# Host-side packing of the small parameters into one load, and a reordered start-up of the sample rows, the first RMS and the first modulation units

A Trainium2 kernel in raw Bass, reviewed for correctness before it was run.

## The reference

~~~python
import math, functools
import jax, jax.numpy as jnp
from jax import lax
import numpy as np
D_MODEL = 2048
BATCH = 1
SEQ = 256
DEPTH = 1
DEC_BATCH = 8
DEC_SEQ = 8
PAST_LEN = 2048
PAGE_SIZE = 128
MIX_WIDTH = D_MODEL
LRU_WIDTH = MIX_WIDTH // 2
LRU_HEADS = 8
LRU_BLOCK = LRU_WIDTH // LRU_HEADS
CONV_W = 4
LRU_C = 8.0
ATTN_WIDTH = MIX_WIDTH - LRU_WIDTH
HEAD_DIM = 128
N_HEADS = ATTN_WIDTH // HEAD_DIM
N_KV_HEADS = 2
GROUP = N_HEADS // N_KV_HEADS
WINDOW = 128
ROPE_THETA = 10000.0
D_FF = 5504
N_MOD = 9
EPS = 1e-6
NEG = -1e30
IN_SPLITS = (LRU_WIDTH, 2 * LRU_WIDTH, 2 * LRU_WIDTH + N_HEADS * HEAD_DIM,
             2 * LRU_WIDTH + (N_HEADS + N_KV_HEADS) * HEAD_DIM)
IN_COLS = 2 * LRU_WIDTH + (N_HEADS + 2 * N_KV_HEADS) * HEAD_DIM
kernel_name = 'hymba_rglru_swa_macaron_step'
def _rmsnorm(x, g):
    xf = x.astype(jnp.float32)
    y = xf * lax.rsqrt(jnp.mean(xf * xf, axis=-1, keepdims=True) + EPS) * g.astype(jnp.float32)
    return y.astype(x.dtype)
def _swiglu(h, wg, wu, wd):
    return (jax.nn.silu(h @ wg) * (h @ wu)) @ wd
def _rope(x, pos):
    half = HEAD_DIM // 2
    inv = ROPE_THETA ** (-jnp.arange(half, dtype=jnp.float32) / half)
    ang = pos.astype(jnp.float32)[:, None] * inv[None, :]
    shape = (pos.shape[0],) + (1,) * (x.ndim - 3) + (half,)
    cos = jnp.cos(ang).reshape(shape)
    sin = jnp.sin(ang).reshape(shape)
    xf = x.astype(jnp.float32)
    x1, x2 = xf[..., :half], xf[..., half:]
    return jnp.concatenate([x1 * cos - x2 * sin, x2 * cos + x1 * sin], axis=-1).astype(x.dtype)
def _causal_conv(xb, buf, w, b):
    S = xb.shape[1]
    full = jnp.concatenate([buf.astype(xb.dtype), xb], axis=1)
    y = b
    for j in range(CONV_W):
        y = y + full[:, j:j + S] * w[j]
    return y, full[:, -(CONV_W - 1):]
def _combine(left, right):
    a1, b1 = left
    a2, b2 = right
    return a1 * a2, a2 * b1 + b2
def _rg_lru(xc, h0, w_a, b_a, w_x, b_x, lam):
    B, S, C = xc.shape
    xh = xc.reshape(B, S, LRU_HEADS, LRU_BLOCK)
    r = jax.nn.sigmoid(jnp.einsum('bshi,hij->bshj', xh, w_a) + b_a).reshape(B, S, C)
    gi = jax.nn.sigmoid(jnp.einsum('bshi,hij->bshj', xh, w_x) + b_x).reshape(B, S, C)
    log_a = -LRU_C * r.astype(jnp.float32) * jax.nn.softplus(-lam.astype(jnp.float32))
    a = jnp.exp(log_a)
    u = jnp.sqrt(-jnp.expm1(2.0 * log_a)) * (gi * xc).astype(jnp.float32)
    a_cum, h_cum = lax.associative_scan(_combine, (a, u), axis=1)
    h = a_cum * h0.astype(jnp.float32)[:, None, :] + h_cum
    return h.astype(xc.dtype), h[:, -1]
def _sink_attention(q, k, v, mask, sinks):
    s = jnp.einsum('...qkgd,...skd->...kgqs', q, k).astype(jnp.float32) * (HEAD_DIM ** -0.5)
    s = jnp.where(mask, s, NEG)
    sink = sinks.astype(jnp.float32).reshape(N_KV_HEADS, GROUP, 1, 1)
    m = jnp.maximum(jnp.max(s, axis=-1, keepdims=True), sink)
    p = jnp.exp(s - m)
    probs = p / (jnp.sum(p, axis=-1, keepdims=True) + jnp.exp(sink - m))
    return jnp.einsum('...kgqs,...skd->...qkgd', probs.astype(v.dtype), v)
def _attend_prompt(q, k, v, sinks):
    B, S = q.shape[0], q.shape[1]
    nb = S // WINDOW
    qb = q.reshape(B, nb, WINDOW, N_KV_HEADS, GROUP, HEAD_DIM)
    kb = k.reshape(B, nb, WINDOW, N_KV_HEADS, HEAD_DIM)
    vb = v.reshape(B, nb, WINDOW, N_KV_HEADS, HEAD_DIM)
    def band(t):
        prev = jnp.concatenate([jnp.zeros_like(t[:, :1]), t[:, :-1]], axis=1)
        return jnp.concatenate([prev, t], axis=2)
    qpos = jnp.arange(S).reshape(nb, WINDOW, 1)
    kpos = ((jnp.arange(nb)[:, None] - 1) * WINDOW + jnp.arange(2 * WINDOW)[None, :])[:, None, :]
    mask = (kpos <= qpos) & (kpos >= qpos - WINDOW) & (kpos >= 0)
    out = _sink_attention(qb, band(kb), band(vb), mask[None, :, None, None], sinks)
    return out.reshape(B, S, ATTN_WIDTH), k[:, -WINDOW:], v[:, -WINDOW:]
def _attend_sample(q, k, v, sinks, cache_k, cache_v):
    B, S = q.shape[0], q.shape[1]
    k_all = jnp.concatenate([cache_k.astype(k.dtype), k], axis=1)
    v_all = jnp.concatenate([cache_v.astype(v.dtype), v], axis=1)
    qpos = PAST_LEN + jnp.arange(S)[:, None]
    kpos = PAST_LEN - WINDOW + jnp.arange(WINDOW + S)[None, :]
    mask = (kpos <= qpos) & (kpos >= qpos - WINDOW)
    out = _sink_attention(q, k_all, v_all, mask[None, None, None], sinks)
    return out.reshape(B, S, ATTN_WIDTH), k_all[:, -WINDOW:], v_all[:, -WINDOW:]
def _layer(x, c, conv_buf, h0, pos, attend, p):
    (ada_w, ada_b, g1, g2, g3, f1g, f1u, f1d, w_in, conv_w, conv_b, wa, ba, wx, bx,
     lam, sinks, w_out, f2g, f2u, f2d) = p
    B, S, _ = x.shape
    mod = (jax.nn.silu(c) @ ada_w + ada_b).reshape(B, N_MOD, 1, D_MODEL)
    sh1, sc1, gt1, sh2, sc2, gt2, sh3, sc3, gt3 = [mod[:, i] for i in range(N_MOD)]
    h = _rmsnorm(x, g1) * (1 + sc1) + sh1
    x = x + 0.5 * gt1 * _swiglu(h, f1g, f1u, f1d)
    h = _rmsnorm(x, g2) * (1 + sc2) + sh2
    xb, yb, q, k, v = jnp.split(h @ w_in, IN_SPLITS, axis=-1)
    xc, conv_new = _causal_conv(xb, conv_buf, conv_w, conv_b)
    hs, h_last = _rg_lru(xc, h0, wa, ba, wx, bx, lam)
    lru_out = hs * jax.nn.gelu(yb)
    q = _rope(q.reshape(B, S, N_KV_HEADS, GROUP, HEAD_DIM), pos)
    k = _rope(k.reshape(B, S, N_KV_HEADS, HEAD_DIM), pos)
    v = v.reshape(B, S, N_KV_HEADS, HEAD_DIM)
    attn_out, k_new, v_new = attend(q, k, v, sinks)
    x = x + gt2 * (jnp.concatenate([lru_out, attn_out], axis=-1) @ w_out)
    h = _rmsnorm(x, g3) * (1 + sc3) + sh3
    x = x + 0.5 * gt3 * _swiglu(h, f2g, f2u, f2d)
    return x, conv_new, h_last, k_new, v_new
def setup_inputs(seed: int = 0) -> dict:
    key = jax.random.key(seed)
    ks = iter(jax.random.split(key, 40))
    f32 = jnp.float32
    L = DEPTH
    def nrm(shape, scale):
        return jax.random.normal(next(ks), shape, f32) * scale
    u = jax.random.uniform(next(ks), (L, LRU_WIDTH), f32, 0.9, 0.999)
    return {
        'x_prompt': nrm((BATCH, SEQ, D_MODEL), 1.0),
        'x_sample': nrm((DEC_BATCH, DEC_SEQ, D_MODEL), 1.0),
        'c_prompt': nrm((BATCH, D_MODEL), 1.0),
        'c_sample': nrm((DEC_BATCH, D_MODEL), 1.0),
        'state_conv': nrm((L, DEC_BATCH, CONV_W - 1, LRU_WIDTH), 1.0),
        'state_lru': nrm((L, DEC_BATCH, LRU_WIDTH), 0.5),
        'cache_k_win': nrm((L, DEC_BATCH, WINDOW, N_KV_HEADS, HEAD_DIM), 1.0),
        'cache_v_win': nrm((L, DEC_BATCH, WINDOW, N_KV_HEADS, HEAD_DIM), 1.0),
        'ada_w': nrm((L, D_MODEL, N_MOD * D_MODEL), 0.5 * D_MODEL ** -0.5),
        'ada_b': nrm((L, N_MOD * D_MODEL), 0.02),
        'norm_ffn1': 1.0 + nrm((L, D_MODEL), 0.05),
        'norm_mix': 1.0 + nrm((L, D_MODEL), 0.05),
        'norm_ffn2': 1.0 + nrm((L, D_MODEL), 0.05),
        'ffn1_w_gate': nrm((L, D_MODEL, D_FF), D_MODEL ** -0.5),
        'ffn1_w_up': nrm((L, D_MODEL, D_FF), D_MODEL ** -0.5),
        'ffn1_w_down': nrm((L, D_FF, D_MODEL), D_FF ** -0.5),
        'w_in': nrm((L, D_MODEL, IN_COLS), D_MODEL ** -0.5),
        'conv_w': nrm((L, CONV_W, LRU_WIDTH), CONV_W ** -0.5),
        'conv_b': nrm((L, LRU_WIDTH), 0.02),
        'lru_w_a': nrm((L, LRU_HEADS, LRU_BLOCK, LRU_BLOCK), LRU_BLOCK ** -0.5),
        'lru_b_a': nrm((L, LRU_HEADS, LRU_BLOCK), 0.02),
        'lru_w_x': nrm((L, LRU_HEADS, LRU_BLOCK, LRU_BLOCK), LRU_BLOCK ** -0.5),
        'lru_b_x': nrm((L, LRU_HEADS, LRU_BLOCK), 0.02),
        'lru_lambda': jnp.log(u) - jnp.log1p(-u),
        'attn_sinks': nrm((L, N_HEADS), 1.0),
        'w_out': nrm((L, MIX_WIDTH, D_MODEL), MIX_WIDTH ** -0.5),
        'ffn2_w_gate': nrm((L, D_MODEL, D_FF), D_MODEL ** -0.5),
        'ffn2_w_up': nrm((L, D_MODEL, D_FF), D_MODEL ** -0.5),
        'ffn2_w_down': nrm((L, D_FF, D_MODEL), D_FF ** -0.5),
        'norm_final': 1.0 + nrm((D_MODEL,), 0.05),
    }
def reference(x_prompt, x_sample, c_prompt, c_sample, state_conv, state_lru, cache_k_win, cache_v_win,
              ada_w, ada_b, norm_ffn1, norm_mix, norm_ffn2, ffn1_w_gate, ffn1_w_up, ffn1_w_down,
              w_in, conv_w, conv_b, lru_w_a, lru_b_a, lru_w_x, lru_b_x, lru_lambda, attn_sinks,
              w_out, ffn2_w_gate, ffn2_w_up, ffn2_w_down, norm_final):
    Bp, Sp = x_prompt.shape[0], x_prompt.shape[1]
    pos_p = jnp.arange(Sp)
    pos_s = PAST_LEN + jnp.arange(x_sample.shape[1])
    xp, xs = x_prompt, x_sample
    conv_p, lru_p, k_p, v_p = [], [], [], []
    conv_s, lru_s, k_s, v_s = [], [], [], []
    for l in range(DEPTH):
        p = (ada_w[l], ada_b[l], norm_ffn1[l], norm_mix[l], norm_ffn2[l], ffn1_w_gate[l], ffn1_w_up[l],
             ffn1_w_down[l], w_in[l], conv_w[l], conv_b[l], lru_w_a[l], lru_b_a[l], lru_w_x[l], lru_b_x[l],
             lru_lambda[l], attn_sinks[l], w_out[l], ffn2_w_gate[l], ffn2_w_up[l], ffn2_w_down[l])
        zero_conv = jnp.zeros((Bp, CONV_W - 1, LRU_WIDTH), x_prompt.dtype)
        zero_h = jnp.zeros((Bp, LRU_WIDTH), jnp.float32)
        xp, cp, hp, kp, vp = _layer(xp, c_prompt, zero_conv, zero_h, pos_p, _attend_prompt, p)
        attend_s = functools.partial(_attend_sample, cache_k=cache_k_win[l], cache_v=cache_v_win[l])
        xs, cs, hs, kss, vss = _layer(xs, c_sample, state_conv[l], state_lru[l], pos_s, attend_s, p)
        conv_p.append(cp); lru_p.append(hp); k_p.append(kp); v_p.append(vp)
        conv_s.append(cs); lru_s.append(hs); k_s.append(kss); v_s.append(vss)
    y_prompt = _rmsnorm(xp, norm_final)
    y_sample = _rmsnorm(xs, norm_final)
    return (y_prompt, y_sample,
            jnp.stack(conv_p), jnp.stack(lru_p), jnp.stack(k_p), jnp.stack(v_p),
            jnp.stack(conv_s), jnp.stack(lru_s), jnp.stack(k_s), jnp.stack(v_s))
_drawn_inputs = setup_inputs
def setup_inputs(seed=0):
    import zlib
    import numpy as np
    out = dict(_drawn_inputs(seed))
    spreads = {}
    factors = {'norm_ffn1': 7.835, 'norm_ffn2': 7.506, 'lru_b_a': 8.0, 'lru_b_x': 8.0, 'attn_sinks': 8.0}
    for name, (base, spread) in spreads.items():
        noise = np.random.default_rng([zlib.crc32(name.encode()), seed]).standard_normal(out[name].shape)
        drawn = base * np.exp(spread * noise) if base else spread * noise
        out[name] = __import__('jax').numpy.asarray(drawn.astype(out[name].dtype))
    for name, factor in factors.items():
        out[name] = (out[name] * factor).astype(out[name].dtype)
    return out
~~~

## The kernel before

This version passed the check below.

Parts that the change does not touch are left out, as marked.

~~~python
from contextlib import ExitStack
import concourse.bass as bass
from concourse import mybir
ALU = mybir.AluOpType
ACT = mybir.ActivationFunctionType
AX = mybir.AxisListType
F32 = mybir.dt.float32
F32R = mybir.dt.float32r
P = 128
D = 2048
KB = D // P
SEQ = 256
NB = 8
DS = 8
SAMP = NB * DS
T = SEQ + SAMP
NC_ = NB + 1
D_FF = 5504
FB = D_FF // P
CB = 8
CHUNKS = FB // CB
TAIL = FB - CHUNKS * CB
LRU = 1024
LH = LRU // P
CONV = 4
NH = 8
NKV = 2
GRP = NH // NKV
WIN = 128
N_MOD = 9
EPS = 1e-6
SCALE = float(P) ** -0.5
GELU_C = 0.7978845608028654
PAST = 2048
RAW = 4
MODS = 8
SPLIT = 4
UNIT = 1024
HB = UNIT // P
ACC = 4
TU = 2 * TAIL * P
QUARTERS = 4
PASSES, E = 8, 2
# ... lines 44 to 47 left out
CH_U = CB * 4 + KB
CH_G = CB * 2 + KB
TAIL_U = TAIL * 4 + KB // 2
TAIL_G = TAIL * 2 + KB
U_MIX = U_F1 + CHUNKS * CH_U + TAIL_U
G_MIX = G_C1 + (CHUNKS - 1) * CH_G + TAIL_G
MIX_BLOCKS = 4 + NKV * (GRP + 2 * GRP)
U_OUT = U_MIX + 2 * MIX_BLOCKS
G_OUT = G_MIX + MIX_BLOCKS + 2 * LH
U_F2 = U_OUT + 2 * KB
G_F2 = G_OUT + KB
U_END = U_F2 + CHUNKS * CH_U + TAIL_U
ACT_FREED = 4 * LH
X_OUT = (CHUNKS + 1) * KB
X_F2 = X_OUT + KB
H_BASE = (0, KB, 3 * KB)
Q = KB // 4
IN_TURN = ((0, 0), (0, 1), (1, 0), (1, 1))
SIDE_BY_SIDE = ((0, 0), (1, 0), (0, 1), (1, 1))
X_MOVES = 10
WARM_UP, WARM_HEAD = 22, 10
EARLY = (11, 13)
SUMMED = (None, 0, KB - 1, 2 * KB - 2)
SET_UP = 2
def mixer_plan():
    order = [(24 + kv, "k", kv, 0) for kv in range(NKV)] + [(26 + kv, "v", kv, 0) for kv in range(NKV)]
    for kv in range(NKV):
        order += [(16 + GRP * kv + h, "q", kv, h) for h in range(GRP)]
        for h in range(GRP):
            order += [(GRP * kv + h, "x", kv, h), (LH + GRP * kv + h, "y", kv, h)]
    groups, gates, freed, by = [], {}, [], {"V": G_MIX, "A": 0}
    for _, kind, kv, h in order:
        groups.append(G_MIX + len(freed))
        of_head = {"x": h - 1 if h else None, "y": h if h == GRP - 1 else None}.get(kind)
        if of_head is not None:
            gates[GRP * kv + of_head] = G_MIX + len(freed) + 1
        for _ in range(3 if of_head is not None else 1):
            who = "A" if kind in "xy" else "V"
            by[who] += 1
            freed.append((who, by[who]))
    return [o[0] for o in order], [o[1:] for o in order], groups, gates, freed
MIX_ORDER, MIX_KIND, MIX_GROUP, GATE_GROUP, MIX_FREED = mixer_plan()
def act_count(kind, head):
# ... lines 91 to 94 left out
def tail_plan():
    order = [(0, 1, 2) if q % 2 == 0 else (1, 0, 2) for q in range(4)]
    places, by, done = {}, {"A": 0, "V": 0}, {}
    for q in range(4):
        for i, t in enumerate(order[q]):
            who = "A" if (3 * q + i) % 2 == 0 else "V"
            by[who] += 1
            done[q, t] = (who, by[who])
            places[q, t] = (4, 5, 6, 0, 1, 2, 3)[(3 * q + i) % 7]
    return order, places, done
Y_ORDER, Y_BANK, Y_DONE = tail_plan()
PRM_DMAS = 14
TOK_DMAS = 2 + 2 * NB
C_NORM, C_CW, C_CB, C_BA, C_BX, C_LAM, C_ADAB = 0, 64, 96, 104, 112, 120, 128
C_SCONV = C_ADAB + N_MOD * KB
C_SLRU = C_SCONV + NB * 3 * LH
N_PRM = C_SLRU + NB * LH
INS = ['x_prompt', 'x_sample', 'c_prompt', 'c_sample', 'state_conv', 'state_lru', 'cache_k_win', 'cache_v_win',
       'ada_units', 'ada_b', 'norm_ffn1', 'norm_mix', 'norm_ffn2', 'ffn1_gate_units', 'ffn1_up_units', 'ffn1_down_units',
       'ffn1_tail_units', 'in_units', 'conv_w', 'conv_b', 'lru_w_a', 'lru_b_a', 'lru_w_x', 'lru_b_x', 'lru_lambda', 'attn_sinks',
       'out_units', 'ffn2_gate_units', 'ffn2_up_units', 'ffn2_down_units', 'ffn2_tail_units', 'norm_final', 'identity', 'tables']
OUTS = [('y_prompt', (1, SEQ, D)), ('y_sample', (NB, DS, D)),
        ('conv_prompt', (1, 1, 3, LRU)), ('lru_prompt', (1, 1, LRU)),
        ('k_prompt', (1, 1, WIN, NKV, P)), ('v_prompt', (1, 1, WIN, NKV, P)),
        ('conv_sample', (1, NB, 3, LRU)), ('lru_sample', (1, NB, LRU)),
        ('k_sample', (1, NB, WIN, NKV, P)), ('v_sample', (1, NB, WIN, NKV, P))]
def build(nc, io):
    ctx = ExitStack()
    with ctx:
        def sb(name, shape, dt=F32):
            return ctx.enter_context(nc.sbuf_tensor(name, shape, dt))
        def sem(name):
            return ctx.enter_context(nc.semaphore(name))
# ... lines 128 to 132 left out
        with nc.sbuf_tensor("h_hi", [P, KB, T], F32R) as h_hi, nc.sbuf_tensor("h_lo", [P, KB, T], F32R) as h_lo:
            pass
        h_free = sb("h_free", [P, 2 * KB * T])
        mod = sb("mod", [P, N_MOD * KB, NC_])
        prm = sb("prm", [P, N_PRM])
        ident = sb("ident", [P, P])
        ones = sb("ones", [P, P])[:, :]
        c_t = sb("c_t", [P, KB, 32])
        small = sb("small", [P, 96])
        with nc.sbuf_tensor("a_hi", [P, CB, T], F32R) as a_hi, nc.sbuf_tensor("a_lo", [P, CB, T], F32R) as a_lo:
# ... lines 143 to 162 left out
        sum_sq, at = carve(at, T)
        diag, _ = carve(at, 3, P)
        sq, at = carve(at, 2, T)
        mod_raw_2, ffn_end = carve(at, MODS // 2, UNIT)
        part, _ = carve(0, 2, CB, T)
        prods = (prod, xn[:, 0:2, :], silu_g, prod)
        x_tok, _ = carve(0, 3, D)
        x_first, _ = carve(2 * CB * T, E, SEQ)
        c_tok, _ = carve(3 * D, D)
        prm_tok, _ = carve(ffn_end, 5, P)
        y_tok, _ = carve(0, 3, D)
        mix, at = carve(0, KB, T)
        k_t, at = carve(at, NKV, T)
        swapped, at = carve(at, T)
        ck_t, at = carve(at, NB, P)
        q_p, at = carve(at, GRP, SEQ)
        q_s, at = carve(at, NB, GRP, DS)
        tok, at = carve(at, 5, NKV, P)
        score, at = carve(at, 3 * P)
# ... lines 182 to 198 left out
        st, at = carve(at, 288)
        at = early = max(at, ffn_end)
        tables, at = carve(at, 2 * 3 * P + 4 + 2 * T)
        ck_tok, at = carve(at, NB, P)
        cv_tok, at = carve(at, NB, P)
# ... lines 204 to 209 left out
        st_rows = mod_raw_2[:, 0, 0:3 * P]
        mask_p = tables[:, 0:3 * P]
        mask_s = [tables[:, 3 * P + (P + SAMP) * b:3 * P + (P + SAMP) * (b + 1)] for b in range(2)]
        group_of = tables[:, 6 * P:6 * P + 4]
        cos = tables[:, 6 * P + 4:6 * P + 4 + T]
        sin = tables[:, 6 * P + 4 + T:6 * P + 4 + 2 * T]
        sinks = small[:, 0:8]
        sink_s = small[:, 8:10]
# ... lines 218 to 233 left out
        psum = ctx.enter_context(nc.psum_tensor("ps", [P, 8, 512], F32))
        acc = [psum[:, b, 0:T] for b in range(ACC)]
        B_MOD, B_MODT, B_NORM = 4, 6, 7
        B_SCORE, B_PT, B_TOK, B_O = 4, 5, 6, 7
        B_LAST = ACC - 1
# ... lines 239 to 243 left out
        lo_done = sem("lo_done")
        unit_done = sem("unit_done")
        dve_freed = sem("dve_freed")
        act_freed = sem("act_freed")
        c_in, prm_in, ident_in, tables_in = map(sem, ("c_in", "prm_in", "ident_in", "tables_in"))
        x_in = [sem(f"x_in{t}") for t in range(3)]
        ck_in, cv_in, gates_in, sinks_in = map(sem, ("ck_in", "cv_in", "gates_in", "sinks_in"))
        set_up = sem("set_up")
        prod_ready = sem("prod_ready")
        c_silu, c_turned, prm_turned, c_ready, prm_ready = map(sem, ("c_silu", "c_turned", "prm_turned", "c_ready", "prm_ready"))
        x_turned, x_moved = sem("x_turned"), sem("x_moved")
        first_squares, first_rms, first_root, diag_ready, root_spread = map(
            sem, ("first_squares", "first_rms", "first_root", "diag_ready", "root_spread"))
        all_scaled, pair_done, pool_prod = sem("all_scaled"), sem("pair_done"), sem("pool_prod")
        blank, first_scaled = sem("blank"), sem("first_scaled")
        mod_row_ready = sem("mod_row_ready")
        mod_turned = sem("mod_turned")
        mod_half = sem("mod_half")
        mod_done = sem("mod_done")
# ... lines 263 to 267 left out
        scale_ready = sem("scale_ready")
        xn_ready, h_hi_ready, h_ready = map(sem, ("xn_ready", "h_hi_ready", "h_ready"))
        samp_ready, samp_hi_ready, samp_lo_ready = map(sem, ("samp_ready", "samp_hi_ready", "samp_lo_ready"))
        silu_ready, a_hi_ready, a_ready = map(sem, ("silu_ready", "a_hi_ready", "a_ready"))
        swapped_ready, rope_done, tok_turned, tok_ready, tok_stored = map(
            sem, ("swapped_ready", "rope_done", "tok_turned", "tok_ready", "tok_stored"))
        ck_turned, ck_ready = sem("ck_turned"), sem("ck_ready")
        scored, masked, maxed, exp_done, probs_ready, pt_turned, pt_copied, o_ready, o_copied = map(
            sem, ("scored", "masked", "maxed", "exp_done", "probs_ready", "pt_turned", "pt_copied", "o_ready", "o_copied"))
        xc_ready, gates_ready, gate_acts, gel_z, gel_t, lru_done, state_saved = map(
            sem, ("xc_ready", "gates_ready", "gate_acts", "gel_z", "gel_t", "lru_done", "state_saved"))
        gelu_ready = sem("gelu_ready")
# ... lines 280 to 335 left out
        def _(sp):
# ... lines 337 to 347 left out
            def spare_load(n, group):
                row = (group * MODS + n) * P
                sp.dma_start(spare_slot(n, group), ada[row:row + P, :]).then_inc(spare_landed[group == 35], 16)
            def ffn(u0, layer, with_mod):
                gate, up, down, down_tail = (f"ffn{layer}_{part}_units" for part in ("gate", "up", "down", "tail"))
# ... lines 353 to 412 left out
            def head_unit(u):
# ... lines 414 to 416 left out
                else:
                    n = u - PASSES * 4
                    load(u, None, 'ffn1_down_units', n)
            sp.dma_start(ident[:, :], io['identity']).then_inc(ident_in, 16)
            for t in range(2):
                sp.dma_start(x_tok[:, t, :], io['x_prompt'][0, t * P:(t + 1) * P, :]).then_inc(x_in[t], 16)
            sp.dma_start(x_tok[0:SAMP, 2, :], io['x_sample'].rearrange("b s n -> (b s) n")).then_inc(x_in[2], 16)
            head_group(0, range(MODS))
            for u in range(3):
# ... lines 426 to 458 left out
            for i in range(4):
                for unit in range(8 * i, 8 * (i + 1)):
                    load(U_OUT + unit, None, 'out_units', unit)
                if i == 2:
                    sp.wait_ge(masked, 12)
# ... lines 464 to 485 left out
        def _(pe):
            mm = nc.tensor.matmul
            def turn(out, in_, n):
                return nc.tensor.transpose(out, in_, ident[0:n, 0:n])
            def arrive(u, turns):
# ... lines 491 to 494 left out
            def products(out, u, j, cols, col, r_hi, r_lo, first, last):
# ... lines 496 to 499 left out
                return mm(out, w_lo, r_hi, start=False, stop=last)
            def mod_unit(part, group):
                spare = isinstance(group, int) and group in (32, 35)
                if spare:
# ... lines 504 to 515 left out
            def mod_turn(group):
# ... lines 517 to 519 left out
                for j in range(2):
                    last = turn(psum[:, B_MODT, j * P:(j + 1) * P], mod_row[:, j * P:(j + 1) * P], P)
                last.then_inc(mod_turned, 1)
            def warm_up(b, times):
                for _ in range(times):
                    mm(psum[:, b, 0:P], ones, ones, start=True, stop=True)
            pe.wait_ge(set_up, SET_UP)
            warm_up(B_NORM, WARM_UP)
            def turn_c():
                pe.wait_ge(c_silu, 1)
                for k in range(KB):
                    last = turn(psum[:, 5, NC_ * k:NC_ * (k + 1)], c_tok[0:NC_, k * P:(k + 1) * P], NC_)
                last.then_inc(c_turned, 1)
            def turn_parameters():
                pe.wait_ge(prm_in, PRM_DMAS * 16)
                for k in range(4):
                    turn(psum[:, B_NORM, P * k:P * (k + 1)], prm_tok[:, k, :], P)
                turn(psum[:, B_MODT, 0:16], prm_tok[0:16, 4, :], 16).then_inc(prm_turned, 1)
            def turn_x(t, b):
                per, width = (4, P) if t < 2 else (8, SAMP)
                if t:
                    pe.wait_ge(x_moved, 4 * (t - 1) + b + 1)
                for m in range(per):
                    k = per * b + m
                    last = mm(psum[:, b, m * width:(m + 1) * width], x_tok[:, t, k * P:(k + 1) * P], ident[:, 0:width],
                              start=True, stop=True)
                last.then_inc(x_turned, 1)
            def spread_root():
                pe.wait_ge(diag_ready, 3)
                for t in range(3):
# ... lines 550 to 552 left out
            def sum_of_squares(n, group=None, between=None):
                pe.wait_ge(summed, SUMMED[n] + KB - 1)
                mm(psum[:, B_NORM, 0:T], ones, sum_sq, start=True, stop=False)
                ahead = 3 if n == 2 else 2
                for part in range(ahead):
                    mod_unit(part, group)
                pe.wait_ge(squared, (n - 1) * KB + KB)
                mm(psum[:, B_NORM, 0:T], ones, sq[:, (KB - 1) % 2, :], start=False, stop=True).then_inc(ms_ready, 1)
                for part in range(ahead, MODS):
                    mod_unit(part, group)
                between()
                for part in range(MODS - 2):
                    mod_unit(part, group + 1)
                mod_turn(group)
                for part in range(MODS - 2, MODS):
                    mod_unit(part, group + 1)
            pe.wait_ge(ident_in, 16)
            pe.wait_ge(x_in[0], 16)
            for b in range(4):
                turn_x(0, b)
            turn_c()
            pe.wait_ge(x_in[1], 16)
            for b in range(4):
                turn_x(1, b)
            pe.wait_ge(c_ready, 1)
            pe.wait_ge(blank, 1)
            pe.wait_ge(x_in[2], 16)
            turn_x(2, 0)
            mod_unit(0, 0)
            turn_x(2, 1)
            mod_unit(1, 0)
            mod_unit(2, 0)
            spread_root()
            mod_unit(3, 0)
            turn_parameters()
            for part in range(4, MODS):
                mod_unit(part, 0)
            pe.wait_ge(prm_ready, 1)
            mod_turn(0)
            warm_up(B_LAST, WARM_HEAD)
            def pass_unit(e, i):
                u = 4 * e + i
                g = G_F1 + 4 * u
                arrive(u, None)
                if u == 0:
                    pe.wait_ge(x_moved, X_MOVES)
                    pe.wait_ge(samp_lo_ready, 1)
                    order = [(j, m) for j in range(E) for m in range(4)]
                else:
                    order = [(j, m) for m in range(4) for j in range(E)]
                for n, (j, m) in enumerate(order):
                    k = E * e + j
                    if u == 0 or m == 0:
# ... lines 606 to 609 left out
                    if (j, m) == (E - 1, 0) and i == 2 and e < PASSES - 1:
                        for part in range(MODS):
                            mod_unit(part, e + 1)
                    if (j, m) == (E - 1, 1):
                        last.then_inc(pair_done, 1)
# ... lines 615 to 777 left out
            def token_major(kv):
# ... lines 779 to 787 left out
                turn(psum[0:SAMP, B_TOK, 3 * P:4 * P], v_t[:, kv, SEQ:T], P)
                turn(psum[0:SAMP, B_O, 0:P], k_t[:, kv, SEQ:T], P).then_inc(tok_turned, 1)
            def cached_keys(kv, half):
                pe.wait_ge(ck_in, 16 * (kv + 1))
# ... lines 792 to 912 left out
            def turn_states():
                pe.wait_ge(state_saved, LH)
                for t in range(2):
                    turn(psum[:, B_PT, t * P:(t + 1) * P], st[:, t * P:(t + 1) * P], P)
                turn(psum[0:32, B_PT, 2 * P:3 * P], st[:, 2 * P:2 * P + 32], P).then_inc(st_turned, 1)
            sum_of_squares(2, 34, turn_states)
            ffn(U_F2, G_F2, 3 * KB, FB, ACT_FREED, False)
# ... lines 920 to 950 left out
        def _(act):
# ... lines 952 to 963 left out
            def copy_mod():
                run(mod_row, psum[:, B_MOD, 0:256], ACT.Copy).then_inc(mod_row_ready, 1)
            act.dma_start(c_tok[0:1, :], io['c_prompt']).then_inc(c_in, 16)
            act.dma_start(c_tok[1:NC_, :], io['c_sample']).then_inc(c_in, 16)
            act.wait_ge(c_in, 32)
            run(c_tok[0:NC_, :], c_tok[0:NC_, :], ACT.Silu).then_inc(c_silu, 1)
            def square(m, n, ready, count):
                act.wait_ge(ready, count)
# ... lines 972 to 976 left out
            def rms(n):
                act.wait_ge(ms_ready, n)
                run(rms_t, psum[:, B_NORM, 0:T], ACT.Sqrt, bias=eps, scale=1.0 / D).then_inc(rms_ready, 1)
            def modulate(n, sh, first, end, u=None):
                for k in range(first, end):
# ... lines 982 to 1008 left out
            act.wait_ge(scale_ready, 1)
            act.wait_ge(first_scaled, 2)
            for k in range(E):
                run(h_hi[:, k, 0:SEQ], x_first[:, k, :], ACT.Identity, scale=mod[:, KB + k, 0:1],
# ... lines 1013 to 1331 left out
        def _(dve):
# ... lines 1333 to 1345 left out
            def add_mod(group):
                at = mod[:, bass.ds(group * 4, 4), :].rearrange("p (h c) n -> p h c n", c=2)
                bias = prm[:, bass.ds(group * 4 + C_ADAB, 4)].rearrange("p (h c) -> p h c", c=2)
                add_sums(group, at, bias)
            def add_pairs(group):
                blk = slice(E * group, E * (group + 1))
                at = mod[:, 0:2 * KB, :].rearrange("p (h k) n -> p h k n", h=2)[:, :, blk, :]
                bias = prm[:, C_ADAB:C_ADAB + 2 * KB].rearrange("p (h k) -> p h k", h=2)[:, :, blk]
                add_sums(group, at, bias)
            def add_sums(group, at, bias):
                src = psum[:, B_MODT, 0:2 * P].rearrange("p (c j h n) -> p j h c n", c=2, j=2, h=2)[:, :, :, :, 0:NC_]
                bias = bias.unsqueeze(3).broadcast_to((P, 2, 2, NC_))
                dve.wait_ge(mod_turned, group + 1)
# ... lines 1359 to 1363 left out
            def copy_c():
                dve.wait_ge(c_turned, 1)
                src = psum[:, 5, 0:NC_ * KB].rearrange("p (k c) -> p k c", c=NC_)
                v.tensor_copy(c_t[:, :, 0:NC_], src).then_inc(c_ready, 1)
            def scale(n, vector, k0, blocks, groups):
                at = mod[:, KB * vector + k0:KB * vector + k0 + blocks, :]
                w = prm[:, C_NORM + KB * n + k0:C_NORM + KB * n + k0 + blocks].unsqueeze(2).broadcast_to((P, blocks, NC_))
                dve.wait_ge(mod_done, groups)
                v.scalar_tensor_tensor(out=at, in0=at, scalar=1.0, in1=w, op0=ALU.add, op1=ALU.mult).then_inc(scale_ready, 1)
# ... lines 1373 to 1410 left out
                        lo_part(n, sh, k - 2)
                        if k == 2:
                            samples(n, sh, 1)
                    if k < end:
                        normed(n, sc, k)
                        if n and k % Q == 0:
                            samples(n, sh, k)
                    if n == 0 and k - 2 >= first:
                        lo_part(n, sh, k - 2)
            def parameters():
                dve.wait_ge(prm_turned, 1)
                v.tensor_copy(prm[:, 0:2 * P], psum[:, B_NORM, 0:2 * P])
                v.tensor_copy(prm[:, 2 * P:2 * P + 16], psum[:, B_MODT, 0:16])
                v.tensor_copy(prm[:, C_SCONV:N_PRM], psum[:, B_NORM, 2 * P:4 * P]).then_inc(prm_ready, 1)
                dve.wait_ge(prm_ready, 1)
            def lru_constants():
                lam = prm[:, C_LAM:C_LAM + LH]
                chain(v.tensor_scalar(sp_s, lam, -1.0, None, ALU.mult))
                v.tensor_tensor(sp_e, lam, sp_s, ALU.max).then_inc(sp_ready, 1)
                dve.wait_ge(sp_exp, 1)
                chain(v.tensor_scalar(sp_q, sp_e, 2.0, None, ALU.add))
                chain(v.reciprocal(sp_q, sp_q))
                chain(v.tensor_tensor(sp_e, sp_e, sp_q, ALU.mult))
                chain(v.tensor_tensor(sp_s, sp_e, sp_e, ALU.mult))
# ... lines 1435 to 1441 left out
                v.tensor_scalar(m4sp, sp_s, -4.0, None, ALU.mult)
                v.tensor_scalar(half_ba, prm[:, C_BA:C_BA + LH], 0.5, None, ALU.mult)
                v.tensor_scalar(half_bx, prm[:, C_BX:C_BX + LH], 0.5, None, ALU.mult)
                v.tensor_copy(final_norm, prm[:, C_NORM + 3 * KB:C_NORM + 4 * KB])
            def move_x(t, b):
                per, width = (4, P) if t < 2 else (8, SAMP)
                dve.wait_ge(x_turned, 4 * t + b + 1)
                v.tensor_copy(x[:, per * b:per * (b + 1), t * P:t * P + width],
                              psum[:, b, 0:per * width].rearrange("p (k n) -> p k n", n=width)).then_inc(x_moved, 1)
            for b in range(4):
                move_x(0, b)
            copy_c()
            for b in range(4):
                move_x(1, b)
            for b in range(2):
                move_x(2, b)
            dve.wait_ge(first_rms, 1)
            v.reciprocal(rstd_tok, rstd_tok).then_inc(first_root, 1)
            dve.wait_ge(first_root, 1)
            for t in range(3):
                v.tensor_scalar(diag[:, t, :], ident[:, :], rstd_tok[:, t:t + 1], None, ALU.mult).then_inc(diag_ready, 1)
            dve.wait_ge(root_spread, 1)
            v.tensor_copy(rstd, psum[:, 5, 0:T]).then_inc(rstd_ready, 1)
            dve.wait_ge(rstd_ready, 1)
            dve.wait_ge(x_moved, X_MOVES)
            v.tensor_tensor(h_samp[:, 0:E, :], x[:, 0:E, SEQ:T], rstd[:, SEQ:T].unsqueeze(1).broadcast_to((P, E, SAMP)),
                            ALU.mult).then_inc(first_scaled, 1)
            v.tensor_tensor(x_first, x[:, 0:E, 0:SEQ], rstd[:, 0:SEQ].unsqueeze(1).broadcast_to((P, E, SEQ)),
                            ALU.mult).then_inc(first_scaled, 1)
            parameters()
            add_pairs(0)
            scale(0, 1, 0, E, 1)
            dve.wait_ge(first_scaled, 2)
            dve.wait_ge(scale_ready, 1)
            split(0)
            for k in range(E):
                v.tensor_scalar(xn[:, k % 3, 0:SEQ], x_first[:, k, :], mod[:, KB + k, 0:1], mod[:, k, 0:1], ALU.mult,
                                ALU.add).then_inc(xn_ready, 1)
                dve.wait_ge(xn_ready, k + 1)
# ... lines 1481 to 1846 left out
            dve.wait_ge(tok_ms, 1)
            v.tensor_scalar(ms_tok[:, 0:2], psum[:, B_NORM, 0:2], 1.0 / D, EPS, ALU.mult, ALU.add).then_inc(tok_part, 1)
            v.tensor_scalar(ms_tok[0:SAMP, 2:3], psum[0:SAMP, B_NORM, 2:3], 1.0 / D, EPS, ALU.mult, ALU.add).then_inc(tok_part, 1)
            dve.wait_ge(tok_rms, 1)
            v.reciprocal(rstd_tok[:, 0:2], rstd_tok[:, 0:2])
# ... lines 1852 to 1861 left out
        def _(pool):
            g = nc.gpsimd
            chained = [0]
            def chain(instruction):
                chained[0] += 1
                instruction.then_inc(pool_chain, 1)
                pool.wait_ge(pool_chain, chained[0])
            g.memset(ones, 1.0).then_inc(set_up, 1)
            g.memset(eps, EPS).then_inc(set_up, 1)
            row = 0
            for name in ('norm_ffn1', 'norm_mix', 'norm_ffn2'):
                pool.dma_start(prm_tok[row:row + KB, 0, :], io[name].rearrange("a (k n) -> (a k) n", n=P)).then_inc(prm_in, 16)
                row += KB
            pool.dma_start(prm_tok[row:row + KB, 0, :], io['norm_final'].rearrange("(k n) -> k n", n=P)).then_inc(prm_in, 16)
            row += KB
            pool.dma_start(prm_tok[row:row + 32, 0, :], io['conv_w'][0].rearrange("j (k n) -> (j k) n", n=P)).then_inc(prm_in, 16)
            row += 32
            pool.dma_start(prm_tok[row:row + 8, 0, :], io['conv_b'].rearrange("a (k n) -> (a k) n", n=P)).then_inc(prm_in, 16)
            pool.dma_start(prm_tok[row + 8:row + 16, 0, :], io['lru_b_a'][0]).then_inc(prm_in, 16)
            pool.dma_start(prm_tok[row + 16:row + 24, 0, :], io['lru_b_x'][0]).then_inc(prm_in, 16)
            pool.dma_start(prm_tok[row + 24:row + 32, 0, :], io['lru_lambda'].rearrange("a (k n) -> (a k) n", n=P)).then_inc(prm_in, 16)
            ada_b = io['ada_b'].rearrange("a (k n) -> (a k) n", n=P)
            pool.dma_start(prm_tok[:, 1, :], ada_b[0:P]).then_inc(prm_in, 16)
            pool.dma_start(prm_tok[0:16, 4, :], ada_b[P:P + 16]).then_inc(prm_in, 16)
            conv = io['state_conv'][0].rearrange("b j (k n) -> (b j k) n", n=P)
            pool.dma_start(prm_tok[:, 2, :], conv[0:P]).then_inc(prm_in, 16)
            pool.dma_start(prm_tok[0:64, 3, :], conv[P:192]).then_inc(prm_in, 16)
            pool.dma_start(prm_tok[64:128, 3, :], io['state_lru'][0].rearrange("b (k n) -> (b k) n", n=P)).then_inc(prm_in, 16)
            def load_cached_keys(kv):
                src = io['cache_k_win'][0, :, :, kv, :].rearrange("b s d -> s b d")
                pool.dma_start(ck_tok, src).then_inc(ck_in, 16)
            def load_cached_values(kv):
                src = io['cache_v_win'][0, :, :, kv, :].rearrange("b s d -> s b d")
                pool.dma_start(cv_tok, src).then_inc(cv_in, 16)
            def load_gates(kv):
                heads = slice(GRP * kv, GRP * (kv + 1))
                pool.dma_start(w_a, io['lru_w_a'][0, heads].rearrange("h i j -> i h j")).then_inc(gates_in, 16)
                pool.dma_start(w_x, io['lru_w_x'][0, heads].rearrange("h i j -> i h j")).then_inc(gates_in, 16)
            def add_squares(n, end, sc=None):
                for m in range(end):
# ... lines 1902 to 1910 left out
                        scaled_samples(sc, m // Q).then_inc(samp_scaled, 1)
            def vec(at, k):
                return mod[:, KB * at + k:KB * at + k + Q, 1:NC_].unsqueeze(3).broadcast_to((P, Q, NB, DS))
            def scaled_samples(sc, q):
                k = q * Q
                out = h_samp[:, k:k + Q, :].rearrange("p k (b s) -> p k b s", s=DS)
                return g.tensor_tensor(out, x[:, k:k + Q, SEQ:T].rearrange("p k (b s) -> p k b s", s=DS), vec(sc, k), ALU.mult)
            def scale_samples():
                pool.wait_ge(rstd_ready, 1)
                pool.wait_ge(first_scaled, 2)
                g.tensor_tensor(h_samp[:, E:KB, :], x[:, E:KB, SEQ:T],
                                rstd[:, SEQ:T].unsqueeze(1).broadcast_to((P, KB - E, SAMP)), ALU.mult).then_inc(all_scaled, 1)
                pool.wait_ge(all_scaled, 1)
            def samples(sc, sh):
                for e in range(PASSES):
                    pool.wait_ge(scale_ready, e + 1)
                    k = e * E
                    out = h_samp[:, k:k + E, :].rearrange("p k (b s) -> p k b s", s=DS)
                    vectors = [mod[:, KB * at + k:KB * at + k + E, 1:NC_].unsqueeze(3).broadcast_to((P, E, NB, DS))
                               for at in (sc, sh)]
                    chain(g.tensor_tensor(out, out, vectors[0], ALU.mult))
                    g.tensor_tensor(out, out, vectors[1], ALU.add).then_inc(samp_ready, 1)
            def squares_and_samples(n, sc):
# ... lines 1934 to 1944 left out
            pool.wait_ge(mod_used, 14 * MODS)
            pool.dma_start(sinks, io['attn_sinks'].broadcast_to((P, NH))).then_inc(sinks_in, 16)
            pool.dma_start(tables, io['tables']).then_inc(tables_in, 16)
            pool.wait_ge(mod_used, 16 * MODS)
            load_cached_keys(0)
# ... lines 1950 to 1952 left out
            load_gates(0)
            for n, (new, old) in enumerate((('k_sample', 'cache_k_win'), ('v_sample', 'cache_v_win'))):
                pool.wait_ge(mod_used, (22 + 2 * n) * MODS)
                pool.dma_start(io[new][0, :, 0:WIN - DS].rearrange("b s h d -> b (s h d)"),
                               io[old][0, :, DS:WIN].rearrange("b s h d -> b (s h d)")).then_inc(cache_stored, 16)
            squares_and_samples(1, 4)
            conv_state = prm[:, C_SCONV:C_SCONV + NB * 3 * LH].rearrange("p (b j k) -> p b j k", j=3, k=LH)
            new_lru_s = st[:, 192:256].rearrange("p (b k) -> p b k", k=LH)
            new_lru_p = st[:, 280:288]
# ... lines 1962 to 2002 left out
def shape_constants(np):
    i, j = np.arange(P)[:, None], np.arange(2 * P)[None, :]
    never = np.float32(-1e30)
    t = np.zeros((P, 6 * P + 4 + 2 * T), np.float32)
    t[:, 0:P] = np.where(j[:, :P] <= i, 0, never)
    t[:, P:3 * P] = np.where((j <= P + i) & (j >= i), 0, never)
    step, seq = i % DS, i // (GRP * DS)
    new = np.arange(SAMP)[None, :]
    for half in range(2):
        m = t[:, 3 * P + (P + SAMP) * half:3 * P + (P + SAMP) * (half + 1)]
        m[:, 0:P] = np.where(j[:, :P] >= step, 0, never)
        m[:, P:] = np.where((new // DS == 4 * half + seq) & (new % DS <= step), 0, never)
    t[:, 6 * P:6 * P + 4] = (i // DS % GRP == np.arange(GRP)[None, :])
    pos = np.concatenate([np.arange(SEQ), np.tile(PAST + np.arange(DS), NB)]).astype(np.float32)
    inv = (np.float32(10000.0) ** (-np.arange(64, dtype=np.float32) / np.float32(64))).astype(np.float32)
    ang = inv[:, None] * pos[None, :]
    c, s = np.cos(ang), np.sin(ang)
    t[:, 6 * P + 4:6 * P + 4 + T] = np.concatenate([c, c])
    t[:, 6 * P + 4 + T:] = np.concatenate([-s, s])
    return {'identity': np.eye(P, dtype=np.float32), 'tables': t}
def weight_units(np, inputs):
    def units(pieces):
        return np.concatenate([p.reshape(P, -1) for p in pieces])
    def cut(w, k0, k1, c0, c1):
        return w.reshape(-1, P, w.shape[1])[k0:k1, :, c0:c1].transpose(1, 0, 2)
    def halves(w, block):
        return [cut(w, h * HB, (h + 1) * HB, block * P, (block + 1) * P) for h in range(2)]
    def quarters(w, block):
        return [cut(w, q * Q, (q + 1) * Q, block * P, (block + 2) * P) for q in range(QUARTERS)]
    w = {name: np.asarray(inputs[name])[0] for name in ('ada_w', 'ffn1_w_gate', 'ffn1_w_up', 'ffn1_w_down', 'w_in', 'w_out',
                                                        'ffn2_w_gate', 'ffn2_w_up', 'ffn2_w_down')}
    pairs = w['ada_w'][:, 0:2 * D].reshape(D, 2, PASSES, E * P).transpose(0, 2, 1, 3).reshape(D, 2 * D)
    ada = np.concatenate([pairs, w['ada_w'][:, 2 * D:]], axis=1)
    laid = {'ada_units': ada.reshape(MODS, 2, P, -1, 512).transpose(3, 0, 2, 1, 4).reshape(-1, UNIT)}
    for layer in (1, 2):
        for part in ('gate', 'up'):
# ... lines 2039 to 2043 left out
            laid[f'ffn{layer}_{part}_units'] = units(first + [u for block in range(begin, FB) for u in halves(m, block)])
        m = w[f'ffn{layer}_w_down']
        laid[f'ffn{layer}_down_units'] = units([cut(m, c * CB, (c + 1) * CB, n * P, (n + 1) * P)
                                                for c in range(CHUNKS) for n in range(KB)])
        laid[f'ffn{layer}_tail_units'] = units([cut(m, CHUNKS * CB, FB, 2 * n * P, 2 * (n + 1) * P) for n in range(KB // 2)])
    first = [u for both in zip(*(quarters(w['w_in'], MIX_ORDER[2 * i]) for i in range(2))) for u in both]
    laid['in_units'] = units(first + [u for block in MIX_ORDER[4:] for u in halves(w['w_in'], block)])
    laid['out_units'] = units([halves(w['w_out'], 4 * i + m)[1 - half] for i in range(4) for half in range(2) for m in range(4)])
    return laid
def kernel(**inputs):
    import numpy as np
    import concourse.bacc as bacc
    from concourse.bass_utils import run_bass_kernel_spmd
    nc = bacc.Bacc("TRN2", target_bir_lowering=False, num_devices=1)
    data = {**inputs, **weight_units(np, inputs), **shape_constants(np)}
    arrays, io = {}, {}
    for name in INS:
        a = np.ascontiguousarray(data[name])
        arrays[f"in_{name}"] = a
        io[name] = nc.dram_tensor(f"in_{name}", a.shape, mybir.dt.from_np(a.dtype), kind="ExternalInput").ap()
    for name, shape in OUTS:
        io[name] = nc.dram_tensor(f"out_{name}", shape, F32, kind="ExternalOutput").ap()
    build(nc, io)
    r = run_bass_kernel_spmd(nc, [arrays], core_ids=[0])
    return tuple(r.results[0][f"out_{name}"] for name, _ in OUTS)
~~~

## The change

The small vectors (norm weights, convolution and LRU parameters, the modulation bias and the two recurrent states) are laid out on the host as one `[128, 528]` array. A single DMA brings them straight into `prm`, which replaces fourteen small loads, five TensorE transposes and three VectorE copies. With that work gone, the start-up is reordered so that `spread_root` runs as soon as the diagonals exist. The second half of the sample transpose and its move out of PSUM are deferred, so the first scaled blocks, and so the first FFN pass, start earlier.

~~~diff
--- before.py
+++ after.py
@@ -102,18 +102,17 @@
             done[q, t] = (who, by[who])
             places[q, t] = (4, 5, 6, 0, 1, 2, 3)[(3 * q + i) % 7]
     return order, places, done
 Y_ORDER, Y_BANK, Y_DONE = tail_plan()
-PRM_DMAS = 14
 TOK_DMAS = 2 + 2 * NB
 C_NORM, C_CW, C_CB, C_BA, C_BX, C_LAM, C_ADAB = 0, 64, 96, 104, 112, 120, 128
 C_SCONV = C_ADAB + N_MOD * KB
 C_SLRU = C_SCONV + NB * 3 * LH
 N_PRM = C_SLRU + NB * LH
-INS = ['x_prompt', 'x_sample', 'c_prompt', 'c_sample', 'state_conv', 'state_lru', 'cache_k_win', 'cache_v_win',
-       'ada_units', 'ada_b', 'norm_ffn1', 'norm_mix', 'norm_ffn2', 'ffn1_gate_units', 'ffn1_up_units', 'ffn1_down_units',
-       'ffn1_tail_units', 'in_units', 'conv_w', 'conv_b', 'lru_w_a', 'lru_b_a', 'lru_w_x', 'lru_b_x', 'lru_lambda', 'attn_sinks',
-       'out_units', 'ffn2_gate_units', 'ffn2_up_units', 'ffn2_down_units', 'ffn2_tail_units', 'norm_final', 'identity', 'tables']
+INS = ['x_prompt', 'x_sample', 'c_prompt', 'c_sample', 'cache_k_win', 'cache_v_win', 'ada_units',
+       'ffn1_gate_units', 'ffn1_up_units', 'ffn1_down_units', 'ffn1_tail_units', 'in_units', 'lru_w_a',
+       'lru_w_x', 'attn_sinks', 'out_units', 'ffn2_gate_units', 'ffn2_up_units', 'ffn2_down_units',
+       'ffn2_tail_units', 'params', 'identity', 'tables']
 OUTS = [('y_prompt', (1, SEQ, D)), ('y_sample', (NB, DS, D)),
         ('conv_prompt', (1, 1, 3, LRU)), ('lru_prompt', (1, 1, LRU)),
         ('k_prompt', (1, 1, WIN, NKV, P)), ('v_prompt', (1, 1, WIN, NKV, P)),
         ('conv_sample', (1, NB, 3, LRU)), ('lru_sample', (1, NB, LRU)),
@@ -168,9 +167,8 @@
         prods = (prod, xn[:, 0:2, :], silu_g, prod)
         x_tok, _ = carve(0, 3, D)
         x_first, _ = carve(2 * CB * T, E, SEQ)
         c_tok, _ = carve(3 * D, D)
-        prm_tok, _ = carve(ffn_end, 5, P)
         y_tok, _ = carve(0, 3, D)
         mix, at = carve(0, KB, T)
         k_t, at = carve(at, NKV, T)
         swapped, at = carve(at, T)
@@ -249,9 +247,9 @@
         x_in = [sem(f"x_in{t}") for t in range(3)]
         ck_in, cv_in, gates_in, sinks_in = map(sem, ("ck_in", "cv_in", "gates_in", "sinks_in"))
         set_up = sem("set_up")
         prod_ready = sem("prod_ready")
-        c_silu, c_turned, prm_turned, c_ready, prm_ready = map(sem, ("c_silu", "c_turned", "prm_turned", "c_ready", "prm_ready"))
+        c_silu, c_turned, c_ready = map(sem, ("c_silu", "c_turned", "c_ready"))
         x_turned, x_moved = sem("x_turned"), sem("x_moved")
         first_squares, first_rms, first_root, diag_ready, root_spread = map(
             sem, ("first_squares", "first_rms", "first_root", "diag_ready", "root_spread"))
         all_scaled, pair_done, pool_prod = sem("all_scaled"), sem("pair_done"), sem("pool_prod")
@@ -529,13 +527,8 @@
                 pe.wait_ge(c_silu, 1)
                 for k in range(KB):
                     last = turn(psum[:, 5, NC_ * k:NC_ * (k + 1)], c_tok[0:NC_, k * P:(k + 1) * P], NC_)
                 last.then_inc(c_turned, 1)
-            def turn_parameters():
-                pe.wait_ge(prm_in, PRM_DMAS * 16)
-                for k in range(4):
-                    turn(psum[:, B_NORM, P * k:P * (k + 1)], prm_tok[:, k, :], P)
-                turn(psum[:, B_MODT, 0:16], prm_tok[0:16, 4, :], 16).then_inc(prm_turned, 1)
             def turn_x(t, b):
                 per, width = (4, P) if t < 2 else (8, SAMP)
                 if t:
                     pe.wait_ge(x_moved, 4 * (t - 1) + b + 1)
@@ -577,18 +570,14 @@
             pe.wait_ge(c_ready, 1)
             pe.wait_ge(blank, 1)
             pe.wait_ge(x_in[2], 16)
             turn_x(2, 0)
+            spread_root()
             mod_unit(0, 0)
+            mod_unit(1, 0)
             turn_x(2, 1)
-            mod_unit(1, 0)
-            mod_unit(2, 0)
-            spread_root()
-            mod_unit(3, 0)
-            turn_parameters()
-            for part in range(4, MODS):
+            for part in range(2, MODS):
                 mod_unit(part, 0)
-            pe.wait_ge(prm_ready, 1)
             mod_turn(0)
             warm_up(B_LAST, WARM_HEAD)
             def pass_unit(e, i):
                 u = 4 * e + i
@@ -1416,14 +1405,8 @@
                         if n and k % Q == 0:
                             samples(n, sh, k)
                     if n == 0 and k - 2 >= first:
                         lo_part(n, sh, k - 2)
-            def parameters():
-                dve.wait_ge(prm_turned, 1)
-                v.tensor_copy(prm[:, 0:2 * P], psum[:, B_NORM, 0:2 * P])
-                v.tensor_copy(prm[:, 2 * P:2 * P + 16], psum[:, B_MODT, 0:16])
-                v.tensor_copy(prm[:, C_SCONV:N_PRM], psum[:, B_NORM, 2 * P:4 * P]).then_inc(prm_ready, 1)
-                dve.wait_ge(prm_ready, 1)
             def lru_constants():
                 lam = prm[:, C_LAM:C_LAM + LH]
                 chain(v.tensor_scalar(sp_s, lam, -1.0, None, ALU.mult))
                 v.tensor_tensor(sp_e, lam, sp_s, ALU.max).then_inc(sp_ready, 1)
@@ -1452,24 +1435,24 @@
                 move_x(0, b)
             copy_c()
             for b in range(4):
                 move_x(1, b)
-            for b in range(2):
-                move_x(2, b)
             dve.wait_ge(first_rms, 1)
             v.reciprocal(rstd_tok, rstd_tok).then_inc(first_root, 1)
             dve.wait_ge(first_root, 1)
             for t in range(3):
                 v.tensor_scalar(diag[:, t, :], ident[:, :], rstd_tok[:, t:t + 1], None, ALU.mult).then_inc(diag_ready, 1)
+            move_x(2, 0)
             dve.wait_ge(root_spread, 1)
             v.tensor_copy(rstd, psum[:, 5, 0:T]).then_inc(rstd_ready, 1)
             dve.wait_ge(rstd_ready, 1)
-            dve.wait_ge(x_moved, X_MOVES)
+            dve.wait_ge(x_moved, X_MOVES - 1)
             v.tensor_tensor(h_samp[:, 0:E, :], x[:, 0:E, SEQ:T], rstd[:, SEQ:T].unsqueeze(1).broadcast_to((P, E, SAMP)),
                             ALU.mult).then_inc(first_scaled, 1)
             v.tensor_tensor(x_first, x[:, 0:E, 0:SEQ], rstd[:, 0:SEQ].unsqueeze(1).broadcast_to((P, E, SEQ)),
                             ALU.mult).then_inc(first_scaled, 1)
-            parameters()
+            move_x(2, 1)
+            dve.wait_ge(prm_in, 16)
             add_pairs(0)
             scale(0, 1, 0, E, 1)
             dve.wait_ge(first_scaled, 2)
             dve.wait_ge(scale_ready, 1)
@@ -1867,27 +1850,9 @@
                 instruction.then_inc(pool_chain, 1)
                 pool.wait_ge(pool_chain, chained[0])
             g.memset(ones, 1.0).then_inc(set_up, 1)
             g.memset(eps, EPS).then_inc(set_up, 1)
-            row = 0
-            for name in ('norm_ffn1', 'norm_mix', 'norm_ffn2'):
-                pool.dma_start(prm_tok[row:row + KB, 0, :], io[name].rearrange("a (k n) -> (a k) n", n=P)).then_inc(prm_in, 16)
-                row += KB
-            pool.dma_start(prm_tok[row:row + KB, 0, :], io['norm_final'].rearrange("(k n) -> k n", n=P)).then_inc(prm_in, 16)
-            row += KB
-            pool.dma_start(prm_tok[row:row + 32, 0, :], io['conv_w'][0].rearrange("j (k n) -> (j k) n", n=P)).then_inc(prm_in, 16)
-            row += 32
-            pool.dma_start(prm_tok[row:row + 8, 0, :], io['conv_b'].rearrange("a (k n) -> (a k) n", n=P)).then_inc(prm_in, 16)
-            pool.dma_start(prm_tok[row + 8:row + 16, 0, :], io['lru_b_a'][0]).then_inc(prm_in, 16)
-            pool.dma_start(prm_tok[row + 16:row + 24, 0, :], io['lru_b_x'][0]).then_inc(prm_in, 16)
-            pool.dma_start(prm_tok[row + 24:row + 32, 0, :], io['lru_lambda'].rearrange("a (k n) -> (a k) n", n=P)).then_inc(prm_in, 16)
-            ada_b = io['ada_b'].rearrange("a (k n) -> (a k) n", n=P)
-            pool.dma_start(prm_tok[:, 1, :], ada_b[0:P]).then_inc(prm_in, 16)
-            pool.dma_start(prm_tok[0:16, 4, :], ada_b[P:P + 16]).then_inc(prm_in, 16)
-            conv = io['state_conv'][0].rearrange("b j (k n) -> (b j k) n", n=P)
-            pool.dma_start(prm_tok[:, 2, :], conv[0:P]).then_inc(prm_in, 16)
-            pool.dma_start(prm_tok[0:64, 3, :], conv[P:192]).then_inc(prm_in, 16)
-            pool.dma_start(prm_tok[64:128, 3, :], io['state_lru'][0].rearrange("b (k n) -> (b k) n", n=P)).then_inc(prm_in, 16)
+            pool.dma_start(prm[:, :], io['params']).then_inc(prm_in, 16)
             def load_cached_keys(kv):
                 src = io['cache_k_win'][0, :, :, kv, :].rearrange("b s d -> s b d")
                 pool.dma_start(ck_tok, src).then_inc(ck_in, 16)
             def load_cached_values(kv):
@@ -1916,12 +1881,13 @@
                 out = h_samp[:, k:k + Q, :].rearrange("p k (b s) -> p k b s", s=DS)
                 return g.tensor_tensor(out, x[:, k:k + Q, SEQ:T].rearrange("p k (b s) -> p k b s", s=DS), vec(sc, k), ALU.mult)
             def scale_samples():
                 pool.wait_ge(rstd_ready, 1)
-                pool.wait_ge(first_scaled, 2)
+                pool.wait_ge(x_moved, X_MOVES)
                 g.tensor_tensor(h_samp[:, E:KB, :], x[:, E:KB, SEQ:T],
                                 rstd[:, SEQ:T].unsqueeze(1).broadcast_to((P, KB - E, SAMP)), ALU.mult).then_inc(all_scaled, 1)
                 pool.wait_ge(all_scaled, 1)
+                pool.wait_ge(prm_in, 16)
             def samples(sc, sh):
                 for e in range(PASSES):
                     pool.wait_ge(scale_ready, e + 1)
                     k = e * E
@@ -2049,14 +2015,18 @@
     first = [u for both in zip(*(quarters(w['w_in'], MIX_ORDER[2 * i]) for i in range(2))) for u in both]
     laid['in_units'] = units(first + [u for block in MIX_ORDER[4:] for u in halves(w['w_in'], block)])
     laid['out_units'] = units([halves(w['w_out'], 4 * i + m)[1 - half] for i in range(4) for half in range(2) for m in range(4)])
     return laid
+def parameters(np, inputs):
+    order = ('norm_ffn1', 'norm_mix', 'norm_ffn2', 'norm_final', 'conv_w', 'conv_b', 'lru_b_a', 'lru_b_x', 'lru_lambda',
+             'ada_b', 'state_conv', 'state_lru')
+    return {'params': np.concatenate([np.asarray(inputs[name]).reshape(-1, P).T for name in order], axis=1)}
 def kernel(**inputs):
     import numpy as np
     import concourse.bacc as bacc
     from concourse.bass_utils import run_bass_kernel_spmd
     nc = bacc.Bacc("TRN2", target_bir_lowering=False, num_devices=1)
-    data = {**inputs, **weight_units(np, inputs), **shape_constants(np)}
+    data = {**inputs, **weight_units(np, inputs), **parameters(np, inputs), **shape_constants(np)}
     arrays, io = {}, {}
     for name in INS:
         a = np.ascontiguousarray(data[name])
         arrays[f"in_{name}"] = a
~~~

## The check

The check is the build for the chip, then a run in the instruction-level simulator with its race detector on. The run must end, and the outputs must be finite and agree with the reference within bounds. The ways it can end:

A. it passes
B. a data race: two accesses to the same memory (SBUF, PSUM or DRAM) that nothing orders, a PSUM bank conflict among them
C. a semaphore race: a wait that different increments can meet, or an increment or clear that is not ordered with a wait and can change what the wait sees
D. deadlock or hang: instructions wait on each other for ever, whether the build finds the cycle, the simulator stops, or the run times out
E. NaN or inf turns up in an output or on the way
F. wrong values: finite, but they differ from the reference by more than the check allows
G. a read of memory that was never written or still holds another tile's data, or an access out of bounds
H. the build refuses the kernel: no space, an operand or instruction that the hardware rules do not allow, or a check of the builder such as low-precision accumulation
I. the chip stops the program with an error

## The review, before the run

**Parameter layout.** The host order gives 4·16 = 64 norm columns, 32 for `conv_w`, 8 each for `conv_b`, `lru_b_a`, `lru_b_x` and `lru_lambda`, then 144, 192 and 64. The offsets 64, 96, 104, 112, 120, 128, 272 and 464 match `C_CW` to `C_SLRU`, and the total is `N_PRM` = 528. Reshape to rows of 128 followed by `.T` is what the old transposes produced. The dtype stays fp32. Safe.

**`prm` ordering.** `prm` is its own tensor, written by one DMA that adds 16. DVE waits `prm_in` at 16 before `add_pairs(0)`, its first shown read. Pool waits for it in `scale_samples`. ACT is ordered through `scale_ready`. Safe. A leftover use of `prm_tok`, `prm_turned` or `prm_ready` in the omitted code cannot be excluded, but is unlikely.

**PSUM.**
- Bank 5: PE waits `c_ready` before `spread_root`. Its next writer comes after `x_moved` reaches 10, which follows the `rstd` copy in DVE order.
- Bank 6 no longer carries parameters, so `mod_turn(0)` needs no `prm_ready`.
- Bank 3: `warm_up(B_LAST, ...)` used to be covered by `prm_ready`. It is now covered by `diag_ready` at 3, which follows `move_x(1, 3)`.
- Banks 0 and 1: `turn_x(2, b)` waits `x_moved` at 5 and 6. `pass_unit` waits for 10.

**Counts and deadlock.** DVE raises `x_moved` to 8, then writes the diagonals, then runs `move_x(2, 0)` (needs `x_turned` 9). PE runs `turn_x(2, 0)` before `spread_root`, so both advance. `X_MOVES - 1` = 9 is right for blocks 0 and 1. `move_x(2, 1)` needs `x_turned` 10, and PE's path to it needs nothing later from DVE. No cycle.

**Pool.** `scale_samples` drops `first_scaled` for `x_moved` at 10. That increment follows the `h_samp[:, 0:E]` write in DVE order, and the earlier version already relied on in-order DVE completion (three copies, one `prm_ready`). Safe.

**SBUF overlays: the place that deserves the least trust.** `x_tok, _ = carve(0, 3, D)` covers elements 0 to 6143 per partition, so `x_tok[:, 2, :]` is 4096 to 6143. `x_first, _ = carve(2 * CB * T, E, SEQ)` starts at 2·8·320 = 5120 and ends at 5631. Those are columns 1024 to 1535 of the sample rows, that is blocks k = 8 to 11.

`turn_x(2, 1)` has `per` = 8 and reads `x_tok[:, t, k * P:(k + 1) * P]` for k = 8 to 15. Its first four matmuls read exactly those bytes, on all 128 partitions.

Before the change, DVE had run both `move_x(2, b)` and waited `x_moved` at `X_MOVES` before writing `x_first`. Every transpose of `x_tok` was therefore finished. Now the write waits only for `root_spread`, `rstd_ready` and `x_moved` at 9. The ninth move depends on `x_turned` 9, which is `turn_x(2, 0)`.

PE raises `root_spread` before `mod_unit(0, 0)`, `mod_unit(1, 0)` and `turn_x(2, 1)`. DVE's only wait on the last transpose is inside `move_x(2, 1)`, which now comes after the `x_first` write. Nothing orders PE's read against DVE's write in either direction.

The overlap in time is also likely. After `root_spread`, DVE has one 320-column copy and one small multiply before `x_first`. PE has two modulation units, which depend on weight loads, before the transpose. If DVE wins, sample blocks 8 to 11 of `x` take scaled prompt data and the sample outputs are wrong too. With the race detector on, the unordered pair should be reported first.

`diag` is also written earlier than before. Its exact offset is in omitted lines, so a second overlap cannot be excluded.

Chances: A 4%, B 87%, C 1%, D 2%, E 1%, F 3%, G 1%, H 1%, I 0%.

Forecast: B

## The result

The version failed with a data race.

~~~text
RaceCondition: Single-core race (core 0)
WRITE(work) without proper synchronization with prior op READ(work) which is PE instruction #90, but this WRITE is only synchronized with PE instructions through #81.
Prior Instruction I-1936 :  PE Matmult wait:S[x_moved]>=6 out=[dt.float32@ps_set+512:[[4096, 128], [1, 64]]] in=[dt.float32@ident_set:[[128, 128], [1, 64]], dt.float32@work_set+5120:[[18500, 128], [1, 128]]] start_tensor_calc=True stop_tensor_calc=True tile_size=(128, 128) tile_position=(0, 0) 
Current Instruction I-13966 : DVE TensorTensor out=[dt.float32@work_set+5120:[[18500, 128], [1, 512]]] in=[dt.float32@x_set:[[5120, 128], [320, 2], [1, 256]], dt.float32@work_set+8640:[[18500, 128], [0, 2], [1, 256]]] op=AluOpType.mult  update:S[first_scaled]++1
~~~

## The repair

A later version passed the same check. Against the failing version:

~~~diff
--- before.py
+++ after.py
@@ -160,19 +160,19 @@
         rstd, at = carve(at, T)
         rms_t = rstd
         sum_sq, at = carve(at, T)
         diag, _ = carve(at, 3, P)
         sq, at = carve(at, 2, T)
         mod_raw_2, ffn_end = carve(at, MODS // 2, UNIT)
         part, _ = carve(0, 2, CB, T)
         prods = (prod, xn[:, 0:2, :], silu_g, prod)
         x_tok, _ = carve(0, 3, D)
-        x_first, _ = carve(2 * CB * T, E, SEQ)
+        x_first = sq[:, 0:E, 0:SEQ]
         c_tok, _ = carve(3 * D, D)
         y_tok, _ = carve(0, 3, D)
         mix, at = carve(0, KB, T)
         k_t, at = carve(at, NKV, T)
         swapped, at = carve(at, T)
         ck_t, at = carve(at, NB, P)
         q_p, at = carve(at, GRP, SEQ)
         q_s, at = carve(at, NB, GRP, DS)
         tok, at = carve(at, 5, NKV, P)
~~~

## Why

The fault is an overlay in the work area whose last ordering was removed by the reordering. `x_tok, _ = carve(0, 3, D)` holds elements 0 to 6143 of each partition, and its third tile, the sample rows, holds 4096 to 6143. `x_first, _ = carve(2 * CB * T, E, SEQ)` starts at 2·8·320 = 5120 and holds 512 elements, 5120 to 5631. Those are columns 1024 to 1535 of the sample rows, so blocks k = 8 to 11.

`turn_x(2, 1)` reads k = 8 to 15. Its first matmul (m = 0, k = 8) reads from 2·2048 + 1024 = 5120, waits for `x_moved` at 4·1 + 1 + 1 = 6, and writes 64 columns at the start of bank 1. That is the tool's prior instruction: `wait:S[x_moved]>=6`, `ps_set+512`, `work_set+5120`. The current instruction is the DVE multiply that writes `x_first`: 512 elements at `work_set+5120`, incrementing `first_scaled`.

Before the change, both `move_x(2, b)` calls and a wait for `x_moved` at `X_MOVES` preceded that write, so every transpose of `x_tok` had finished. After it, DVE waits for `root_spread` and for `X_MOVES - 1`, and `move_x(2, 1)` comes after the write. PE now runs `spread_root()` before `mod_unit(0, 0)`, `mod_unit(1, 0)` and `turn_x(2, 1)`.

The tool's numbers fit, counting from one and one instruction per call.
- The warm-up gives 22, `turn_x(0, b)` 16, `turn_c` 16, `turn_x(1, b)` 16 and `turn_x(2, 0)` 8. With three for `spread_root`, that makes 81.
- Two modulation units of four each would then put the first read of `turn_x(2, 1)` at #90. The bodies of `spread_root` and `mod_unit` are not fully printed, so three and four are inferred.

The repair changes one line: `x_first = sq[:, 0:E, 0:SEQ]`. The tool shows `rstd` at 8640. `sum_sq` follows at 8960, and `sq` starts at 9280. The new `x_first` therefore lies at 9280 to 9535 and 9600 to 9855, clear of `x_tok`. The read and the write no longer share bytes, so the cause is removed and the new start-up order is kept.

`diag` is carved from the same 9280 without advancing `at`, so the new place overlaps it. DVE writes `diag` itself. The reader is taken to be `spread_root`, whose body is not fully printed, and DVE waits for `root_spread` before writing `x_first`. The repaired version passed.

The parameter packing, the new `prm_in` waits and Pool's changed wait order neither the `turn_x(2, 1)` read nor the `x_first` write, so they played no part in this failure. Moving `move_x(2, 1)` ahead of the `x_first` write, with a wait for `X_MOVES`, should also restore the order, at the cost of the delay the change meant to avoid (not run).

The report does not show whether any value was wrong. It names the read as the earlier operation, so in that run the read was recorded first.

## On a chip

Yes, it could do harm: if the multiply lands before the transposes read, sample blocks 8 to 11 of `x` take scaled prompt data and the sample results are wrong. This rests on the code and on the Trainium skill's page "Trainium Architecture — The Big Picture", which says that the engines run in parallel and are ordered only through semaphores. How often the write would win on a chip is not shown.

## The review in hindsight

The forecast was right, in cause and in letter. The deciding step was turning both carves into element ranges, 4096 to 6143 against 5120 to 5631, and then asking what the `x_first` write still waits for. "DVE's only wait on the last transpose is inside `move_x(2, 1)`, which now comes after the `x_first` write" is the missing edge that the tool reported.

One remark went further than its evidence: "The overlap in time is also likely." The lengths of the modulation units and the arrival of their weights were not known, and the tool recorded the read before the write. The forecast did not need that step, since a missing order is enough for the detector.

The doubt left open about `diag` is answered by the carve lines in the repair together with its run. `diag` begins at 9280, clear of `x_tok`, and was not part of the fault; it shares bytes with `sq`, but the repaired version writes it at the same point and passed.

## What to carry to other kernels

When a change moves a consumer past a write, list every buffer that shares bytes with the written one through a hand-made carve, and recompute the ranges in elements. A wait that seems to guard one tensor may also be the only thing that orders the reuse of another. Lowering a count, as from `X_MOVES` to `X_MOVES - 1`, calls for a check of what the dropped increment covered. If the order must go and the buffer moves to other bytes, check there that every earlier read and write is ordered before the new write, and that later users of those bytes wait for the buffer's readers.
